# A change to a kernel

A Trainium2 kernel in raw Bass. Each change is traced through the code before it is run; then its result is given, and at the end why.

## The inputs

From the reference program:

~~~python
D_MODEL = 2048
BATCH = 1
SEQ = 256
DEPTH = 1
MEM_LEN = 256
GRID_W = 64
N_MIXERS = 4
GROUP_W = D_MODEL // N_MIXERS
ML_HEADS = 4
ML_DH = GROUP_W // ML_HEADS
ML_CHUNK = 64
ML_CONV = 3
HG_HEADS = 4
HG_DK = GROUP_W // HG_HEADS
HG_CHUNK = 16
FN_GROUPS = 4
FN_CH = GROUP_W // FN_GROUPS
NA_HEADS = 8
NA_DH = GROUP_W // NA_HEADS
NA_KH = 8
NA_KW = 16
XA_HEADS = 4
XA_DH = D_MODEL // XA_HEADS
MOE_GROUPS = 4
MOE_PER_GROUP = 8
MOE_EXPERTS = MOE_GROUPS * MOE_PER_GROUP
MOE_TOPK = 2
MOE_FF = D_MODEL // 4
MOE_BLOCK = 128
EPS = 1e-6
F32 = jnp.float32
IN_SIZES = (GROUP_W, GROUP_W, GROUP_W, GROUP_W, 4 * ML_HEADS,
            GROUP_W, GROUP_W, GROUP_W, GROUP_W, GROUP_W,
            GROUP_W,
            GROUP_W, GROUP_W, GROUP_W)
IN_W = 13 * GROUP_W + 4 * ML_HEADS
kernel_name = 'hybrid_parallel_heads_hmoe_encoder'
_drawn_inputs = setup_inputs
def setup_inputs(seed: int = 0) -> dict:
    key = jax.random.key(seed)
    ks = jax.random.split(key, 24)
    nrm = lambda k, shape, scale: jax.random.normal(k, shape, F32) * scale
    gain = lambda k, shape: 1.0 + 0.02 * jax.random.normal(k, shape, F32)
    gate_base = jnp.tile(jnp.concatenate([jnp.zeros((ML_HEADS,), F32), jnp.linspace(3.0, 6.0, ML_HEADS, dtype=F32)]), 2)
    dsc = D_MODEL ** -0.5
    return {
        'x': nrm(ks[0], (BATCH, SEQ, D_MODEL), 1.0),
        'mem': nrm(ks[1], (BATCH, MEM_LEN, D_MODEL), 1.0),
        'norm_mix': gain(ks[2], (DEPTH, D_MODEL)),
        'norm_cross': gain(ks[3], (DEPTH, D_MODEL)),
        'norm_ffn': gain(ks[4], (DEPTH, D_MODEL)),
        'norm_final': gain(ks[5], (D_MODEL,)),
        'norm_mem': gain(ks[6], (D_MODEL,)),
        'w_in': nrm(ks[7], (DEPTH, D_MODEL, IN_W), dsc),
        'mlstm_conv': nrm(ks[8], (DEPTH, ML_CONV, 2 * GROUP_W), ML_CONV ** -0.5),
        'mlstm_gate_bias': gate_base[None, :] + nrm(ks[9], (DEPTH, 4 * ML_HEADS), 0.1),
        'hgrn_lower_bound': nrm(ks[10], (DEPTH, GROUP_W), 0.1),
        'na_rpb': nrm(ks[11], (DEPTH, NA_HEADS, 2 * NA_KH - 1, 2 * NA_KW - 1), 0.05),
        'group_gain': gain(ks[12], (DEPTH, D_MODEL)),
        'w_out': nrm(ks[13], (DEPTH, D_MODEL, D_MODEL), dsc),
        'xa_wq': nrm(ks[14], (DEPTH, D_MODEL, D_MODEL), dsc),
        'xa_wk': nrm(ks[15], (DEPTH, D_MODEL, D_MODEL), dsc),
        'xa_wv': nrm(ks[16], (DEPTH, D_MODEL, D_MODEL), dsc),
        'xa_wo': nrm(ks[17], (DEPTH, D_MODEL, D_MODEL), dsc),
        'moe_router_group': nrm(ks[18], (DEPTH, D_MODEL, MOE_GROUPS), dsc),
        'moe_router_expert': nrm(ks[19], (DEPTH, D_MODEL, MOE_EXPERTS), dsc),
        'moe_w1': nrm(ks[20], (DEPTH, MOE_EXPERTS, D_MODEL, MOE_FF), dsc),
        'moe_w3': nrm(ks[21], (DEPTH, MOE_EXPERTS, D_MODEL, MOE_FF), dsc),
        'moe_w2': nrm(ks[22], (DEPTH, MOE_EXPERTS, MOE_FF, D_MODEL), MOE_FF ** -0.5),
    }
def setup_inputs(seed=0):
    import zlib
    import numpy as np
    out = dict(_drawn_inputs(seed))
    spreads = {}
    factors = {'norm_cross': 8.0, 'norm_final': 7.543, 'norm_mem': 8.0, 'na_rpb': 2.695, 'norm_ffn': 8.0}
    for name, (base, spread) in spreads.items():
        noise = np.random.default_rng([zlib.crc32(name.encode()), seed]).standard_normal(out[name].shape)
        drawn = base * np.exp(spread * noise) if base else spread * noise
        out[name] = jnp.asarray(drawn.astype(out[name].dtype))
    for name, factor in factors.items():
        out[name] = (out[name] * factor).astype(out[name].dtype)
    return out
~~~

## The kernel

This version passes the check below. Parts that the changes do not touch are left out, as marked.

~~~python
from contextlib import ExitStack
import numpy as np
import concourse.bass as bass
from concourse import mybir
ALU = mybir.AluOpType
ACT = mybir.ActivationFunctionType
AX = mybir.AxisListType
F32 = mybir.dt.float32
I32 = mybir.dt.int32
U32 = mybir.dt.uint32
U8 = mybir.dt.uint8
F32R = mybir.dt.float32r
P = 128
D = 2048
KT = D // P
T = 256
NT = T // P
GW = 512
NH = 4
CH = 4
NCH = KT // CH
# ... lines 22 to 24 left out
NG = 4
PG = NE // NG
# ... lines 27 to 34 left out
NA_H = 8
NA_D = 64
NA_KW = 16
RPB_R, RPB_C = 15, 31
# ... lines 39 to 42 left out
W_IN = [
# ... lines 44 to 49 left out
G_IN = len(W_IN)
G_WK, G_WV, G_WO, G_WQ, G_XO = G_IN, G_IN + 4, G_IN + 8, G_IN + 12, G_IN + 16
# ... lines 52 to 82 left out
    before = (c[:, None] < c[None, :]) * 1.0
# ... lines 84 to 101 left out
def flat(v):
    if len(v.shape) == 3:
        return v.rearrange("p a b -> p (a b)")
    return v.rearrange("p a b c -> p (a b c)")
# ... lines 106 to 109 left out
def program(nc, ins, out, dbg=None):
    dbg = dbg or {}
    with ExitStack() as ctx:
# ... lines 113 to 117 left out
        arena = Arena(sb("arena", [P, 202 * 256]))
        def at_r(name, kib, shape):
            return nc.alloc_sbuf_tensor_at(name, shape, F32R, offset=base + int(kib * 1024))
        ident = sb("ident", [P, P])
        cols = sb("cols", [P, 104])
        table = sb("table", [1, 128], I32)
        diag = sb("diag", [P, NT, P])
# ... lines 125 to 128 left out
        ps = ctx.enter_context(nc.psum_tensor("ps", [P, 8, 512], F32))
        h = arena(0, NT, D)
        ring_a = [arena(16 + 8 * i, CH, 512) for i in range(RING_A)]
        w_lo = [at_r(f"w_lo{i}", 16 + 8 * i, [P, CH, 512]) for i in range(RING_A)]
        w_hi = [[at_r(f"w_hi{n}{i}", kib + 4 * i, [P, CH // 2, 512]) for i in range(4)] for n, kib in enumerate((0, 168))]
        split = {G_IN: (at_r("x_hi", 64, [P, KT, T]), at_r("x_lo", 48, [P, KT, T])),
                 G_WO: (at_r("y_hi", 136, [P, KT, T]), at_r("y_lo", 64, [P, KT, T])),
                 G_WQ: (at_r("q_hi", 152, [P, KT, T]), at_r("q_lo", 48, [P, KT, T])),
                 G_XO: (at_r("o_hi", 136, [P, KT, T]), at_r("o_lo", 64, [P, KT, T]))}
        xT = arena(48, KT, T)
        memT = arena(64, KT, T)
        mem = arena(80, NT, D)
        y = mem
        kT = arena(96, KT, T)
        v = arena(112, NT, D)
        buf = {}
        buf["q"], buf["k"] = arena(128, NH, T), arena(132, NH, T)
        buf["mv"] = arena(136, NT, NH, P + 1)
        o = 140.25
        for n in ("mo", "hq", "hff", "hfb", "hi", "hg", "fu", "nq", "nk", "nv"):
# ... lines 149 to 156 left out
        mixc = arena(193.25, 7 * P + GRID_W)
        flipm, tri = mixc[:, 0:P], [mixc[:, P:2 * P], mixc[:, 2 * P:3 * P]]
# ... lines 159 to 164 stand in the diff
        lf = arena(126, 2, T, parts=NH)
        gb = arena(96, 2, T, parts=NH)
# ... lines 167 to 173 stand in the diff
        msw = [arena(110, 3, P), arena(120, 3, P)]
        marg = [arena(122, T), arena(123, T)]
# ... lines 176 to 200 left out
        before, ones, iota, iotap = (routec[:, 0:P], routec[:, P:2 * P], routec[:, 2 * P:2 * P + SLOTS],
                                     routec[:, 2 * P + SLOTS:])
# ... lines 203 to 221 left out
        fgain = arena(136, D)
        res = arena(144, NT, D)
        def bank(b, *shape):
            w = int(np.prod(shape))
            vv = ps[:, b, 0:w]
            if len(shape) == 2:
                return vv.rearrange("p (a b) -> p a b", b=shape[1])
            if len(shape) == 3:
# ... lines 230 to 241 stand in the diff
                  "xs_pe", "xs_max", "xs_p", "xs_diag", "xs_t", "xs_tev", "xs_o", "xs_oa", "xs_od",
                  "r_pe", "r_dve", "r_act", "g_pe", "g_act", "g_dve", "sg_pe", "sg_act", "tab_dve",
# ... lines 244 to 255 left out
        def dense_chunk(g, i):
            if g < G_IN:
                w, c0 = ins["w_in"][0], W_IN[g][2]
            else:
                base = G_IN + 4 * ((g - G_IN) // 4)
                w, c0 = ins[w_src[base]][0], 512 * (g - base)
            return w[i * CH * P:(i + 1) * CH * P, c0:c0 + 512].rearrange("(c p) n -> p c n", p=P)
# ... lines 263 to 265 left out
            return of_expert((g1, g3)[m], e).rearrange("(p k) n -> p k n", k=KT)[:, ECH * i:ECH * (i + 1), :]
        def down_chunk(e, i):
# ... lines 268 to 281 stand in the diff
                    if c >= RING_A:
                        sp.wait_ge(S["chunk_used"], c - RING_A + 1)
                    sp.dma_start(ring_a[i], dense_chunk(g, i)).then_inc(s_ring[i], 16)
            for g in range(4):
                load_dense(g)
                if g == 0:
# ... lines 288 to 293 stand in the diff
            for g in range(4, G_WO):
                load_dense(g)
            def load_up(e, n, m, i):
                if not (isinstance(n, int) and n == 0):
                    sp.wait_ge(S["up_used0" if m == 0 else "up_used1"], n * ECH + (i + 1 - ECH))
                sp.dma_start(ring_up[m][i], up_chunk(e, m, i)).then_inc(s_up[m][i], 16)
            def load_down(e, n, i):
                if not (isinstance(n, int) and n == 0):
                    sp.wait_ge(S["dn_used"], n * ECH + (i + 1 - ECH))
                sp.dma_start(ring_dn[i], down_chunk(e, i)).then_inc(s_dn[i], 16)
# ... lines 304 to 309 left out
            sp.wait_ge(S["chunk_used"], G_IN * NCH)
            sp.dma_start(h, ins["x"][0].rearrange("(j p) d -> p j d", p=P)).then_inc(S["x_in"], 16)
            for g in range(G_WO, G_XO + 4):
                load_dense(g)
            sp.wait_ge(S["xs_o"], XA_H)
            with nc.allow_non_contiguous_dma(reason="router columns"):
                sp.dma_start(wr[:, :, 0:NG], ins["moe_router_group"][0].rearrange("(c p) n -> p c n", p=P)).then_inc(S["wr_in"], 16)
                sp.dma_start(wr[:, :, NG:], ins["moe_router_expert"][0].rearrange("(c p) n -> p c n", p=P)).then_inc(S["wr_in"], 16)
            sp.dma_start(routec, ins["c_route"]).then_inc(S["route_in"], 16)
# ... lines 319 to 321 left out
            sp.wait_ge(S["chunk_used"], (G_XO + 4) * NCH)
# ... lines 323 to 326 left out
            sp.wait_ge(S["tab_dve"], 3)
# ... lines 328 to 332 left out
            sp.wait_ge(S["c_tp"], 1)
            sp.dma_start(fgain, ins["norm_final"].rearrange("(a d) -> a d", a=1).to_broadcast([P, D])).then_inc(S["fgain_in"], 16)
            for j in range(NT):
                sp.wait_ge(S["fin_dve"], j + 1)
                sp.dma_start(out[0, j * P:(j + 1) * P, :], res[:, j, :]).then_inc(S["out_done"], 16)
            sp.wait_ge(S["out_done"], 16 * NT)
        @block.gpsimd
        def _(pool):
# ... lines 341 to 352 left out
            for m in range(NA_H // 2 * NT):
# ... lines 354 to 360 left out
                for g in range(2):
                    r = 2 * j + 1 - g
                    for u in range(2):
                        hd = 2 * i + u
                        src = bass.AP(tensor=rpb.tensor, offset=rpb.offset + hd * RPB_R * RPB_C + (7 - r) * RPB_C - 48,
                                      ap=[[1, GRID_W], [RPB_C, 4], [1, GRID_W]])
                        pool.dma_start(nbias[m % 2][g * 64:(g + 1) * 64, u, :].rearrange("p (a w) -> p a w", w=GRID_W),
                                       src).then_inc(S["bias_in0" if m % 2 == 0 else "bias_in1"], 16)
        @block.tensor
        def _(pe):
# ... lines 371 to 382 left out
            def turn_split(n, src, scales, part=range(KT // 2)):
                for kk in part:
                    q = n * (KT // 2) + kk
                    if kk >= 4:
                        pe.wait_ge(S["ts_hi"], q - 3)
                        pe.wait_ge(S["ts_lo"], q - 3)
                    o_ = bank(4 + kk % 4, 2, NT, P)
                    for u in range(2):
                        for j in range(NT):
# ... lines 392 to 400 stand in the diff
                turn_(at, h, [ident[:]] * 2, part=(2 * n, 2 * n + 1))
            def dense_split(g, feature_major, act, part=range(NCH)):
                b0 = 2 * (g % 2)
                a_hi, a_lo = act
                for i in part:
                    if i == 0 and g >= 2:
                        pe.wait_ge(S["proj_a"], g - 1)
                        pe.wait_ge(S["proj_b"], g - 1)
                    n_split, hi_ring = split_chunk(g, i)
                    for c in range(CH):
                        k, half = i * CH + c, 2 * n_split + c // 2
                        if c % 2 == 0:
                            pe.wait_ge(S["w_lo"], half + 1)
                        hi, lo = hi_ring[half % 4][:, c % 2, :], w_lo[i][:, c, :]
                        if feature_major:
                            for n in range(4):
                                o_ = ps[:, b0 + n // 2, (n % 2) * T:(n % 2 + 1) * T]
                                cut = slice(n * P, (n + 1) * P)
                                mm(o_, hi[:, cut], a_hi[:, k, :], start=(k == 0 and n % 2 == 0), stop=False, skip_group_check=True)
                                mm(o_, hi[:, cut], a_lo[:, k, :], start=False, stop=False, skip_group_check=True)
                                last = mm(o_, lo[:, cut], a_hi[:, k, :], start=False, stop=(k == KT - 1), skip_group_check=True)
                        else:
                            for j in range(NT):
                                o_, rows_ = ps[:, b0 + j, :], slice(j * P, (j + 1) * P)
                                mm(o_, a_hi[:, k, rows_], hi, start=(k == 0), stop=False)
                                mm(o_, a_hi[:, k, rows_], lo, start=False, stop=False)
                                last = mm(o_, a_lo[:, k, rows_], hi, start=False, stop=(k == KT - 1))
                    last.then_inc(S["chunk_used"], 1)
# ... lines 429 to 445 left out
                                          start=(k == 0), stop=(k == KT - 1))
                    last.then_inc(S["chunk_used"], 1)
# ... lines 448 to 457 stand in the diff
                pe.wait_ge(S["gate_act"], 2)
                for j in range(NT):
                    for kind in range(4):
                        last = mm(bank(4, NT, 4, NH)[:, j, kind, :], gr[:, kind, j * P:(j + 1) * P], ident[0:NH, 0:NH],
                                  start=True, stop=True)
                last.then_inc(S["gate_pe"], 1)
                pe.wait_ge(S["cmix_in"], 16)
                pe.wait_ge(S["silu_act"], 2)
# ... lines 466 to 468 left out
                pe.wait_ge(S["gate_dve"], 4)
            def ml_scores(hd):
# ... lines 471 to 475 left out
                last.then_inc(S["ml_pe_s"], 1)
                for w in range(2):
                    last = mm(bank(6, 2, T)[:, w, :], selh[:, hd, :], gm[:, w, :], start=True, stop=True)
                last.then_inc(S["ml_pe_m"], 1)
            def ml_values(hd):
                for w in range(2):
# ... lines 482 to 485 left out
                    o_ = bank(7 if w == 0 else 5, NT, P + 1)
                    parts = [(0, 0, 0, True, True), (1, 1, 0, True, False), (1, 2, 1, False, True)] if w == 0 else \
                            [(0, 0, 0, True, False), (0, 1, 1, False, True), (1, 2, 1, True, True)]
# ... lines 489 to 510 stand in the diff
                if G_ML <= g < G_ML + NH:
                    ml_values(g - G_ML)
                if G_ML - 1 <= g < G_ML - 1 + NH:
                    ml_scores(g - G_ML + 1)
            pe.wait_ge(S["cdft_in"], 16)
            pe.wait_ge(S["proj_a"], G_IN)
            pe.wait_ge(S["proj_b"], G_IN)
# ... lines 518 to 526 left out
            pe.wait_ge(S["mem_in"], 16)
            pe.wait_ge(S["diag_dve"], 2)
# ... lines 529 to 542 left out
            pe.wait_ge(S["silu_act"], 4)
# ... lines 544 to 577 left out
            for m in range(NA_H // 2 * NT):
# ... lines 579 to 594 left out
                for u in range(2):
                    for s in range(NT):
                        last = mm(bank(5, 2, NT, P)[:, u, s, :], npr[:, u, s * P:(s + 1) * P], ident[:], start=True, stop=True)
# ... lines 598 to 600 left out
                if m >= 1:
                    pe.wait_ge(S["na_y"], 2 * m)
                for u in range(2):
                    for s in range(NT):
# ... lines 605 to 614 stand in the diff
            for i in range(NCH):
                pe.wait_ge(S["ts_lo"], 2 * KT // 2 + 2 * (i + 1))
                dense_split(G_WQ, True, split[G_WQ], part=[i])
                if i == 0:
                    group_turned(G_WO, 3, turn_split, 2)
            def xa_scores(hd):
                pe.wait_ge(S["proj_a"], G_WQ + hd + 1)
                pe.wait_ge(S["proj_b"], G_WQ + hd + 1)
# ... lines 623 to 687 left out
            mm(ps[0:1, 6, P:2 * P], ost, ident[:], start=True, stop=True).then_inc(S["r_pe"], 1)
# ... lines 689 to 767 left out
            nc.tensor.matmul(ps[:, 0, 0:P], ident[:], ident[:], start=True, stop=True).then_inc(S["c_tp"], 1)
# ... lines 769 to 792 left out
        def _(act):
            fn = nc.scalar.activation
            steps, calls = [0], [0]
            def step(ins_):
                steps[0] += 1
                ins_.then_inc(S["act_step"], 1)
# ... lines 799 to 808 stand in the diff
                act.wait_ge(S["var_dve"], calls[0])
                fn(st[:, 16:16 + w], st[:, 8:8 + w], ACT.Sqrt).then_inc(S["rs_act"], 1)
            def turned(n, dst, gain, part=range(KT // 2)):
                for kk in part[::2]:
                    act.wait_ge(S["tp_pe"], n * (KT // 2) + kk + 1)
                    for u in range(2):
                        k = 2 * kk + u
                        last = fn(dst[:, k, :], ps[:, 4 + kk % 4, u * T:(u + 1) * T], ACT.Copy, scale=cols[:, gain * KT + k:gain * KT + k + 1])
                    last.then_inc(S["tp_act"], 1)
            def turned_hi(n, dst, gain, part=range(KT // 2)):
                for kk in part:
                    act.wait_ge(S["ts_pe"], n * (KT // 2) + kk + 1)
                    for u in range(2):
                        k = 2 * kk + u
                        last = fn(dst[:, k, :], ps[:, 4 + kk % 4, u * T:(u + 1) * T], ACT.Copy, scale=cols[:, gain * KT + k:gain * KT + k + 1])
                    last.then_inc(S["ts_hi"], 1)
            def high(g, part):
                for i in part:
                    act.wait_ge(s_ring[i], 16 * (g + 1))
                    if g * NCH + i >= 2:
                        act.wait_ge(S["chunk_used"], g * NCH + i - 1)
                    n, hi_ring = split_chunk(g, i)
                    for u in range(2):
                        fn(hi_ring[(2 * n + u) % 4][:], ring_a[i][:, 2 * u:2 * u + 2, :], ACT.Copy).then_inc(S["w_hi"], 1)
            def dense_out(g, dst, scale=1.0):
                act.wait_ge(S["chunk_used"], NCH * (g + 1))
                fn(dst, ps[:, 2 * (g % 2), :] if len(dst.shape) == 2 else bank(2 * (g % 2), NH, P), ACT.Copy, scale=scale).then_inc(S["proj_a"], 1)
            def w_in_out(g, name, fm, _, scale):
                if name == "mv":
                    dst = buf[name][:, 0, :, 0:P]
                elif fm:
                    dst = flat(buf[name][:, 0:2, :])
# ... lines 841 to 846 stand in the diff
                    act.wait_ge(S["conv_dve"], 2)
                    fn(flat(buf["k"]), flat(buf["k"]), ACT.Silu).then_inc(S["silu_act"], 1)
                if g in (3, 4, 8):
# ... lines 850 to 852 left out
                    fn(flat(b_), flat(b_), ACT.Sigmoid if g == 3 else ACT.Silu).then_inc(S["silu_act"], 1)
                if g == 5:
                    act.wait_ge(S["gate_dve"], 2)
                    step(fn(gl, gt[:, 1::2, :], ACT.Abs))
                    step(fn(gl, gl, ACT.Exp, scale=-1.0))
# ... lines 858 to 874 stand in the diff
                    act.wait_ge(S["ml_arg"], 2 * hd + 2)
                    if hd >= 1:
                        act.wait_ge(S["ml_sw"], 2 * hd - 1 + w)
                    nm = bank(6, 2, T)[:, w, :]
                    tiles = [(marg[w], 0, 0), (nm, 1, 0), (marg[w], 1, 1)] if w == 0 else [(marg[w], 0, 0), (nm, 0, 1), (marg[w], 1, 1)]
                    for n, (src, j, u) in enumerate(tiles):
                        last = fn(mw[w][:, n, :], src[:, j * P:(j + 1) * P], ACT.Exp, bias=mlc[:, u, w, hd:hd + 1])
                    last.then_inc(S["ml_w"], 1)
            def ml_normaliser(hd):
                if hd >= 1:
                    act.wait_ge(S["ml_y"], hd)
                for w in range(2):
# ... lines 887 to 903 stand in the diff
            turned(0, memT, 3)
            act.wait_ge(S["fn_pe"], 2)
            fn(y[:, 0, 2 * GW:3 * GW], ps[:, 4, :], ACT.Copy).then_inc(S["fn_act"], 1)
            for w, name in enumerate(("hff", "hfb")):
                f = flat(buf[name])
# ... lines 909 to 911 left out
                fn(flat(htmp), f, ACT.Abs).then_inc(S["hp_act"], 1)
                act.wait_ge(S["hp_act"], 4 * w + 1)
                fn(flat(htmp), flat(htmp), ACT.Exp, scale=-1.0).then_inc(S["hp_act"], 1)
                act.wait_ge(S["hp_act"], 4 * w + 2)
                fn(flat(htmp), flat(htmp), ACT.Ln, bias=1.0).then_inc(S["hp_act"], 1)
                act.wait_ge(S["hp_dve"], w + 1)
                fn(f, flat(htmp), ACT.Exp).then_inc(S["hp_act"], 1)
            for _ in range(2):
                rsqrt(NT)
            for s in range(2 * HG_LEVELS):
                act.wait_ge(S["h_sub"], s + 1)
                fn(flat(he[s % 2]), flat(he[s % 2]), ACT.Exp).then_inc(S["h_exp"], 1)
# ... lines 924 to 927 left out
            fn(y[:, 0, GW:2 * GW], ps[:, 4, :], ACT.Copy).then_inc(S["h_oev"], 1)
            rsqrt(NT * NH)
            rsqrt(NT)
            for m in range(NA_H // 2 * NT):
# ... lines 932 to 938 left out
                if m >= 1:
                    act.wait_ge(S["na_o"], m)
                fn(npt.rearrange("p u s t -> p (u s t)"), ps[:, 5, :], ACT.Copy).then_inc(S["na_tev"], 1)
# ... lines 942 to 958 stand in the diff
            squares(h, arena(184, D))
            rsqrt(NT)
            def xa_exp(hd):
# ... lines 962 to 964 left out
                for j in range(NT):
                    fn(xp[hd][:, j, :], bank(4 + hd, NT, T)[:, j, :], ACT.Exp, bias=st[:, 52 + j:53 + j], scale=st[:, 62 + j:63 + j],
                       accum_out=st[:, 54 + j:55 + j]).then_inc(S["xs_p"], 1)
            def xa_turned(hd):
                act.wait_ge(S["xs_t"], hd + 1)
                fn(flat(xpt[hd]), ps[:, 4 + hd, :], ACT.Copy).then_inc(S["xs_tev"], 1)
            def xa_out_hi(hd):
                b0 = 2 * (hd % 2)
                act.wait_ge(S["xs_o"], hd + 1)
                fn(split[G_XO][0][:, 4 * hd:4 * hd + 4, :].rearrange("p c t -> p (c t)"), flat(ps[:, b0:b0 + 2, :]), ACT.Copy).then_inc(S["xs_oa"], 1)
# ... lines 975 to 1005 left out
            for k in range(0, KT, 2):
                act.wait_ge(S["g_pe"], k + 1)
                fn(xsT[:, k, 0:SLOTS], ps[:, 4 + k % 4, :], ACT.Copy, scale=ffn_gain[:, k:k + 1]).then_inc(S["g_act"], 1)
            act.wait_ge(S["sg_pe"], 1)
            fn(flat(selgT), flat(ps[:, 4:6, :]), ACT.Copy).then_inc(S["sg_act"], 1)
# ... lines 1011 to 1014 left out
            def up_out(n, m):
# ... lines 1016 to 1018 left out
                fn(up_ev[:, m, :], ps[:, m, :], ACT.Copy).then_inc(S["ev_g" if m == 0 else "ev_u"], 1)
            def silu(n):
# ... lines 1021 to 1023 left out
                fn(flat(sg), flat(bank(2, ECH, EB)), ACT.Silu).then_inc(S["e_sg"], 1)
            def down_out(n):
# ... lines 1026 to 1028 left out
                fn(dn_ev[0], ps[:, 4, :], ACT.Copy).then_inc(S["ev_a"], 1)
            def output(n, s):
# ... lines 1031 to 1033 left out
                fn(ysT[:, 0:8, bass.ds(s, EB)].rearrange("p (b c) t -> p b c t", b=2),
                   ps[:, 6, :].rearrange("p (c b t) -> p b c t", c=4, b=2), ACT.Copy).then_inc(S["e_ya"], 1)
# ... lines 1036 to 1063 left out
            for s in range(SLOTS // P):
                for kk in range(4):
                    if n % 2 == 0:
                        act.wait_ge(S["c_tp"], n + 2)
                        fn(ys[:, s, kk * 512:(kk + 1) * 512], ps[:, 4 + n % 4, :], ACT.Copy).then_inc(S["c_act"], 1)
                    n += 1
            for j in range(NT):
                act.wait_ge(S["c_add"], 4 * (j + 1))
                fn(arena(104, D), h[:, j, :], ACT.Square, accum_out=st[:, 0:1]).then_inc(S["sq_act"], 1)
                rsqrt(1)
        @block.vector
        def _(dve):
# ... lines 1076 to 1081 left out
            def rsqrt(w, inv):
                calls[0] += 1
                ss, var, root, r, t_ = st[:, 0:w], st[:, 8:8 + w], st[:, 16:16 + w], st[:, 24:24 + w], st[:, 32:32 + w]
                V.tensor_scalar(var, ss, inv, EPS, ALU.mult, ALU.add).then_inc(S["var_dve"], 1)
                dve.wait_ge(S["rs_act"], calls[0])
                step(V.reciprocal(r, root))
                step(V.tensor_tensor(t_, r, r, ALU.mult))
                step(V.scalar_tensor_tensor(t_, t_, -0.5, var, ALU.mult, ALU.mult))
                step(V.scalar_tensor_tensor(r, t_, 1.5, r, ALU.add, ALU.mult))
# ... lines 1091 to 1094 left out
            def row_scale():
                row_rms()
                for j in range(NT):
                    last = V.tensor_scalar(diag[:, j, :], ident[:], st[:, 24 + j:25 + j], None, ALU.mult)
                last.then_inc(S["diag_dve"], 1)
# ... lines 1100 to 1107 left out
            def turned_lo(n, dst, hi, gain, part=range(KT // 2)):
                for kk in part:
                    dve.wait_ge(S["ts_hi"], n * (KT // 2) + kk + 1)
                    for u in range(2):
                        k = 2 * kk + u
                        last = V.scalar_tensor_tensor(dst[:, k, :], ps[:, 4 + kk % 4, u * T:(u + 1) * T],
                                                      cols[:, gain * KT + k:gain * KT + k + 1], hi[:, k, :].bitcast(F32),
                                                      ALU.mult, ALU.subtract)
                    last.then_inc(S["ts_lo"], 1)
            def low(g, part):
                for i in part:
                    n, hi_ring = split_chunk(g, i)
                    for u in range(2):
                        dve.wait_ge(S["w_hi"], 2 * n + u + 1)
                        V.tensor_tensor(w_lo[i][:, 2 * u:2 * u + 2, :], ring_a[i][:, 2 * u:2 * u + 2, :],
                                        hi_ring[(2 * n + u) % 4][:].bitcast(F32), ALU.subtract).then_inc(S["w_lo"], 1)
            def dense_out(g, dst, scale=1.0):
                dve.wait_ge(S["chunk_used"], NCH * (g + 1))
                src = ps[:, 2 * (g % 2) + 1, :] if len(dst.shape) == 2 else bank(2 * (g % 2) + 1, NH, P)
                (V.tensor_copy(dst, src) if scale == 1.0 else V.tensor_scalar(dst, src, scale, None, ALU.mult)).then_inc(S["proj_b"], 1)
            def dense_add(g, n):
                dve.wait_ge(S["chunk_used"], NCH * (g + 1))
# ... lines 1130 to 1132 left out
            def group_norm(m):
# ... lines 1134 to 1140 left out
                last.then_inc(S["y_done"], 1)
            def w_in_out(g, name, fm, _, scale):
# ... lines 1143 to 1149 left out
                if g == 0:
                    dve.wait_ge(S["cmask_in"], 16)
                    step(V.tensor_copy(hmask.rearrange("p d l t -> p (d l t)"), hmask_f))
                if g == 1:
                    dve.wait_ge(S["proj_a"], 2)
                    dve.wait_ge(S["proj_b"], 2)
                    for n, (raw, dst) in enumerate((("mq", "q"), ("mk", "k"))):
# ... lines 1157 to 1162 left out
                            last = V.scalar_tensor_tensor(o_, i_, tap(0, c), o_, ALU.mult, ALU.add)
                        step(last)
                        for c in range(NH):
# ... lines 1166 to 1174 stand in the diff
                        last = V.tensor_scalar(gt[:, kind, :], ps[0:NH, 5 + kind // 2, (kind % 2) * T:(kind % 2 + 1) * T],
                                               gbias[:, kind:kind + 1], None, ALU.add)
                    last.then_inc(S["gate_dve"], 1)
                if g == 5:
                    dve.wait_ge(S["gate_dve"], 2)
                    dve.wait_ge(S["gate_act"], 1)
# ... lines 1181 to 1184 left out
                    step(V.tensor_tensor(gr[:, 0:2, :], gt[:, 0::2, :], gb, ALU.subtract))
# ... lines 1186 to 1188 left out
                    V.tensor_scalar(gm, gm, -1.0, None, ALU.mult).then_inc(S["gate_dve"], 1)
            dve.wait_ge(S["eye_in"], 16)
# ... lines 1191 to 1199 stand in the diff
                for w in range(2):
                    if hd >= 1:
                        dve.wait_ge(S["ml_w"], 2 * hd - 1 + w)
                    V.tensor_tensor(marg[w].rearrange("p (j t) -> p j t", j=NT), bank(6, 2, NT, P)[:, w], bc_mid(tri[w], NT),
                                    ALU.add).then_inc(S["ml_arg"], 1)
                dve.wait_ge(S["ml_pe_s"], hd + 1)
# ... lines 1206 to 1215 left out
            def ml_output(hd):
# ... lines 1217 to 1219 left out
                for j in range(NT):
                    step(V.tensor_scalar(mt_, bank(7, NT, P + 1)[:, j, 0:P], rden[:, 0, j:j + 1], None, ALU.mult))
                    last = V.scalar_tensor_tensor(yml[:, j, hd * P:(hd + 1) * P], bank(5, NT, P + 1)[:, j, 0:P], rden[:, 1, j:j + 1],
                                                  mt_, ALU.mult, ALU.add)
                    if j == 0:
# ... lines 1225 to 1234 stand in the diff
                    dve.wait_ge(S["gate_dve"], 4)
                    dve.wait_ge(S["cmix_in"], 16)
                if G_ML < g <= G_ML + NH:
# ... lines 1238 to 1244 stand in the diff
            turned(0, memT, 3)
            dve.wait_ge(S["ml_y"], NH)
            dve.wait_ge(S["silu_act"], 3)
# ... lines 1248 to 1250 left out
            dve.wait_ge(S["proj_a"], G_IN)
            dve.wait_ge(S["proj_b"], G_IN)
            step(V.memset(hone, 1.0))
            for w, name in enumerate(("hff", "hfb")):
# ... lines 1255 to 1257 left out
                V.tensor_tensor(flat(htmp), flat(he[w]), f, ALU.subtract).then_inc(S["hp_dve"], 1)
# ... lines 1259 to 1265 left out
            V.tensor_tensor(flat(hqk[1]), flat(buf["hff"]), flat(buf["hfb"]), ALU.add).then_inc(S["hp_dve"], 1)
# ... lines 1267 to 1269 left out
            dve.wait_ge(S["y_done"], 1)
            group_norm(2)
            def halves(x, half):
                vv = flat(x).rearrange("p (b u t) -> p b u t", u=2, t=half)
                return vv[:, :, 0, :], vv[:, :, 1, :]
            def decay(s):
# ... lines 1276 to 1281 left out
                if w == 0:
                    V.tensor_tensor(e0_, mid, b0_, ALU.subtract)
                    V.tensor_tensor(e1_, b1_, mid, ALU.subtract).then_inc(S["h_sub"], 1)
                else:
                    V.tensor_tensor(e0_, b0_, mid, ALU.subtract)
                    V.tensor_tensor(e1_, mid, b1_, ALU.subtract).then_inc(S["h_sub"], 1)
# ... lines 1288 to 1295 left out
            def scores(s):
# ... lines 1297 to 1300 left out
                if lev == HG_LEVELS - 1:
                    o_ = decay_to[:, w, :, P:2 * P] if w == 0 else decay_to[:, w, :, 0:P]
                    V.tensor_copy(o_, bank(b0, NH, P)).then_inc(S["h_cp"], 1)
# ... lines 1304 to 1307 left out
            dve.wait_ge(S["silu_act"], 4)
# ... lines 1309 to 1326 left out
            dve.wait_ge(S["y_done"], 2)
# ... lines 1328 to 1336 left out
            dve.wait_ge(S["silu_act"], 5)
            step(V.tensor_tensor(yh, yh, buf["hg"], ALU.mult))
            group_norm(1)
            for m in range(NA_H // 2 * NT):
# ... lines 1341 to 1353 left out
                dve.wait_ge(S["na_o"], m + 1)
                for u in range(2):
                    c0 = 3 * GW + (2 * i + u) * NA_D
                    V.tensor_scalar(y[:, j, c0:c0 + NA_D], bank(6, 2, NA_D)[:, u, :], st[:, 44 + u:45 + u], None, ALU.mult).then_inc(S["na_y"], 1)
                if m in NA_OUT:
                    n = NA_OUT[m]
# ... lines 1360 to 1370 stand in the diff
                        dense_add(g0 + n - 1, n - 1)
                    if n >= 2:
# ... lines 1373 to 1379 stand in the diff
            row_rms()
            step(V.tensor_scalar(st[:, 62:64], st[:, 24:26], XA_D ** -0.5, None, ALU.mult))
            def xa_max(hd):
# ... lines 1383 to 1385 left out
                step(V.tensor_reduce(st[:, 52:54], bank(4 + hd, NT, T), AX.X, ALU.max))
# ... lines 1387 to 1395 left out
            def xa_out_lo(hd):
# ... lines 1397 to 1399 left out
                V.tensor_tensor(heads(split[G_XO][1]), flat(ps[:, b0:b0 + 2, :]), heads(split[G_XO][0]).bitcast(F32),
                                ALU.subtract).then_inc(S["xs_od"], 1)
# ... lines 1402 to 1440 left out
            for g in range(NG):
                for j in range(NT):
                    src = logit[:, j, NG + PG * g:NG + PG * (g + 1)]
# ... lines 1444 to 1456 left out
            V.tensor_tensor(vdif, fmax8[:, :, 1], fmax8[:, :, 0], ALU.subtract).then_inc(S["r_dve"], 1)
# ... lines 1458 to 1616 left out
~~~

## The check

Each version is built for the chip and then run in the instruction-level simulator with its race detector on. The run must end, and the outputs must be finite and agree with the reference within bounds. A version can fail by a data race, a semaphore race, a deadlock, NaN or inf, wrong values, a read of memory that it has not written, or a refusal by the build. The simulator fills memory that was never written with NaN and refuses most reads of bytes that still belong to an earlier tile.

## Change 1, to the kernel above

~~~diff
--- before.py
+++ after.py
@@ -159,6 +159,7 @@
         selh = mixc[0:NH, 3 * P:7 * P].rearrange("p (h t) -> p h t", h=NH)
         win = mixc[:, 7 * P:]
         wg = arena(197, KT, 16)
+        wg_hi, wg_lo = at_r("wg_hi", 198.5, [P, KT, 16]), at_r("wg_lo", 199.5, [P, KT, 16])
         rows = arena(198, P)
         gt = arena(120, NH, T, parts=NH)
         gl = arena(124, 2, T, parts=NH)
@@ -167,7 +168,7 @@
         gr = arena(98, NH, T, parts=NH)
         gm = arena(102, 2, T, parts=NH)
         gone = arena(104, T)
-        gtok = arena(105, NT, 16)
+        g16 = arena(105, T, parts=16)
         gbias = st[0:NH, 56:60]
         mlc = arena(106, NT, 4, NH)
         mw = [arena(107, 3, P), arena(108.5, 3, P)]
@@ -230,12 +231,12 @@
                 return vv.rearrange("p (a b c) -> p a b c", b=shape[1], c=shape[2])
             return vv
         S = {}
-        for n in ["x_in", "mem_in", "eye_in", "rows_in", "cmix_in", "cdft_in", "cmask_in", "wg_in", "gbias_in",
+        for n in ["x_half0", "x_half1", "x_in", "mem_in", "eye_in", "rows_in", "cmix_in", "cdft_in", "cmask_in", "wg_in", "gbias_in",
                   "bias_in0", "bias_in1", "route_in", "wr_in", "fgain_in", "ffn_in", "out_done",
                   "chunk_used", "proj_a", "proj_b", "act_step", "dve_step", "pool_step",
                   "sq_act", "var_dve", "rs_act", "diag_dve", "tp_pe", "tp_act", "tp_dve", "ts_pe", "ts_hi", "ts_lo",
                   "w_hi", "w_lo", "cols_pe", "cols_act",
-                  "conv_dve", "silu_act", "gate_pe", "gate_dve", "gate_act", "ml_pe_s", "ml_pe_m", "ml_arg",
+                  "conv_dve", "silu_act", "wg_hi", "wg_lo", "gate_pe", "gate_dve", "gate_act", "ml_pe_s", "ml_pe_m", "ml_arg",
                   "ml_w", "ml_sw", "ml_pv", "ml_den", "ml_y", "fn_pe", "fn_act", "fn_dve",
                   "hp_act", "hp_dve", "h_sub", "h_exp", "h_mulq", "h_mulk", "h_pe", "h_cp", "h_o", "h_oev",
                   "na_s", "na_m", "na_max", "na_p", "na_r", "na_t", "na_tev", "na_o", "na_y", "y_done",
@@ -268,14 +269,14 @@
             return of_expert(g2, e).rearrange("(p c) d -> p c d", c=ECH)[:, i, :]
         @block.sync
         def _(sp):
+            for j in range(NT):
+                sp.dma_start(h[:, j, :], ins["x"][0, j * P:(j + 1) * P, :]).then_inc(S["x_half0" if j == 0 else "x_half1"], 16)
             sp.dma_start(ident[:], ins["c_eye"]).then_inc(S["eye_in"], 16)
             for n, name in enumerate(["norm_mix", "norm_cross", "norm_ffn", "norm_mem", "group_gain"]):
                 src = ins[name] if name == "norm_mem" else ins[name][0]
                 sp.dma_start(rows[n * KT:(n + 1) * KT, :], src.rearrange("(k p) -> k p", p=P)).then_inc(S["rows_in"], 16)
             sp.dma_start(rows[80:104, :], ins["mlstm_conv"][0].rearrange("t (c p) -> (t c) p", p=P)).then_inc(S["rows_in"], 16)
-            sp.dma_start(h, ins["x"][0].rearrange("(j p) d -> p j d", p=P)).then_inc(S["x_in"], 16)
             sp.dma_start(ffn_gain[:], ins["norm_ffn"][0].rearrange("(p k) -> p k", k=KT)).then_inc(S["ffn_in"], 16)
-            sp.dma_start(mem, ins["mem"][0].rearrange("(j p) d -> p j d", p=P)).then_inc(S["mem_in"], 16)
             def load_dense(g):
                 for i in range(NCH):
                     c = g * NCH + i
@@ -288,6 +289,7 @@
                     with nc.allow_non_contiguous_dma(reason="gate columns"):
                         sp.dma_start(wg, ins["w_in"][0][:, G_COL:G_COL + 16].rearrange("(c p) n -> p c n", p=P)).then_inc(S["wg_in"], 16)
                         sp.dma_start(gbias, ins["mlstm_gate_bias"][0].rearrange("(k h) -> h k", h=NH)).then_inc(S["gbias_in"], 16)
+                    sp.dma_start(mem, ins["mem"][0].rearrange("(j p) d -> p j d", p=P)).then_inc(S["mem_in"], 16)
                     sp.dma_start(mixc, ins["c_mix"]).then_inc(S["cmix_in"], 16)
                     sp.dma_start(arena(188.25, 5 * 256), ins["c_dft"]).then_inc(S["cdft_in"], 16)
                     sp.dma_start(hmask_f, ins["c_masks"]).then_inc(S["cmask_in"], 16)
@@ -392,9 +394,9 @@
                             k = 2 * kk + u
                             last = mm(o_[:, u, j, :], src[:, j, k * P:(k + 1) * P], scales[j], start=True, stop=True)
                     last.then_inc(S["ts_pe"], 1)
-            def turned_split(n):
-                pe.wait_ge(S["ts_hi"], (n + 1) * (KT // 2))
-                pe.wait_ge(S["ts_lo"], (n + 1) * (KT // 2))
+            def turned_split(n, chunk):
+                pe.wait_ge(S["ts_hi"], n * (KT // 2) + CH // 2 * (chunk + 1))
+                pe.wait_ge(S["ts_lo"], n * (KT // 2) + CH // 2 * (chunk + 1))
             def group_turned(g0, n, turn_, at):
                 pe.wait_ge(S["proj_a"], g0 + n + 1)
                 pe.wait_ge(S["proj_b"], g0 + n + 1)
@@ -448,10 +450,17 @@
             pe.wait_ge(S["eye_in"], 16)
             pe.wait_ge(S["rows_in"], 16 * 6)
             mm(ps[:, 0, 0:104], rows[0:104, :], ident[0:104, 0:104], start=True, stop=True).then_inc(S["cols_pe"], 1)
-            pe.wait_ge(S["x_in"], 16)
+            for j in range(NT):
+                pe.wait_ge(S["x_half0" if j == 0 else "x_half1"], 16)
+            pe.wait_ge(S["cols_act"], 1)
             pe.wait_ge(S["diag_dve"], 1)
-            turn_split(0, h, [diag[:, j, :] for j in range(NT)])
-            turned_split(0)
+            x_scales = [diag[:, j, :] for j in range(NT)]
+            turn_split(0, h, x_scales, part=range(4))
+            for i in range(NCH):
+                turned_split(0, i)
+                dense_split(0, W_IN[0][1], split[G_IN], part=[i])
+                if i < 2:
+                    turn_split(0, h, x_scales, part=(2 * i + 4, 2 * i + 5))
             q, k_ml = buf["q"], buf["k"]
             def ml_gates():
                 pe.wait_ge(S["gate_dve"], 3)
@@ -489,22 +498,22 @@
                     for j, tile, u, a, z in parts:
                         last = mm(o_[:, j, :], msw[w][:, tile, :], buf["mv"][:, u, hd, :], start=a, stop=z)
                     last.then_inc(S["ml_pv"], 1)
-            pe.wait_ge(S["cols_act"], 1)
             for g, (name, fm, _, _) in enumerate(W_IN):
-                dense_split(g, fm, split[G_IN])
+                if g >= 1:
+                    dense_split(g, fm, split[G_IN])
                 if g == 3:
-                    pe.wait_ge(S["wg_in"], 16)
-                    for j in range(NT):
-                        for k in range(KT):
-                            for n, part in enumerate(split[G_IN]):
-                                last = mm(bank(4, NT, 16)[:, j, :], part[:, k, j * P:(j + 1) * P].bitcast(F32), wg[:, k, :],
-                                          start=(k == 0 and n == 0), stop=(k == KT - 1 and n == 1))
+                    pe.wait_ge(S["wg_lo"], 1)
+                    x_hi, x_lo = split[G_IN]
+                    for k in range(KT):
+                        mm(ps[0:16, 4, 0:T], wg_hi[:, k, :], x_hi[:, k, :], start=(k == 0), stop=False)
+                        mm(ps[0:16, 4, 0:T], wg_hi[:, k, :], x_lo[:, k, :], start=False, stop=False)
+                        last = mm(ps[0:16, 4, 0:T], wg_lo[:, k, :], x_hi[:, k, :], start=False, stop=(k == KT - 1))
                     last.then_inc(S["gate_pe"], 1)
+                if g == 4:
                     pe.wait_ge(S["gate_dve"], 1)
                     for kind in range(4):
-                        for j in range(NT):
-                            last = mm(ps[0:NH, 5 + kind // 2, (kind % 2) * T + j * P:(kind % 2) * T + (j + 1) * P],
-                                      gtok[:, j, kind * NH:(kind + 1) * NH], ident[:], start=True, stop=True)
+                        last = mm(ps[0:NH, 5 + kind // 2, (kind % 2) * T:(kind % 2 + 1) * T],
+                                  ident[0:16, kind * NH:(kind + 1) * NH], g16, start=True, stop=True)
                     last.then_inc(S["gate_pe"], 1)
                 if g == G_ML - 1:
                     ml_gates()
@@ -605,10 +614,17 @@
                         last = mm(bank(6, 2, NA_D)[:, u, :], npt[:, u, s, :], buf["nv"][:, s, (2 * i + u) * NA_D:(2 * i + u + 1) * NA_D],
                                   start=(s == 0), stop=(s == NT - 1))
                 last.then_inc(S["na_o"], 1)
-            pe.wait_ge(S["y_done"], 4)
-            turn_split(1, y, [ident[:]] * 2)
-            turned_split(1)
-            for n in range(4):
+            pe.wait_ge(S["y_done"], 3)
+            pe.wait_ge(S["na_y"], 16)
+            turn_split(1, y, [ident[:]] * 2, part=range(4))
+            for i in range(NCH):
+                turned_split(1, i)
+                dense_split(G_WO, False, split[G_WO], part=[i])
+                if i == 1:
+                    pe.wait_ge(S["y_done"], 4)
+                if i < 2:
+                    turn_split(1, y, [ident[:]] * 2, part=(2 * i + 4, 2 * i + 5))
+            for n in range(1, 4):
                 dense_split(G_WO + n, False, split[G_WO])
                 if n >= 1:
                     group_turned(G_WO, n - 1, turn_split, 2)
@@ -799,10 +815,14 @@
                 act.wait_ge(S["act_step"], steps[0])
             def sqrt_table():
                 fn(st[:, 60:61], ident[:, 0:1], ACT.Sqrt)
-            def squares(src, to=None):
+            def squares(src, to=None, halves=()):
                 sqrt_table()
                 to = flat(ps[:, 0:4, :]) if to is None else to
+                for name in halves[:1]:
+                    act.wait_ge(S[name], 16)
                 step(fn(to, src[:, 0, :], ACT.Square, accum_out=st[:, 0:1]))
+                for name in halves[1:]:
+                    act.wait_ge(S[name], 16)
                 fn(to, src[:, 1, :], ACT.Square, accum_out=st[:, 1:2]).then_inc(S["sq_act"], 1)
             def rsqrt(w):
                 calls[0] += 1
@@ -841,6 +861,9 @@
                 else:
                     dst = buf[name][:, 0, :]
                 dense_out(g, dst, scale)
+                if g == 0:
+                    act.wait_ge(S["wg_in"], 16)
+                    fn(wg_hi[:], wg, ACT.Copy).then_inc(S["wg_hi"], 1)
                 if g == 2:
                     act.wait_ge(S["conv_dve"], 1)
                     fn(flat(buf["q"]), flat(buf["q"]), ACT.Silu).then_inc(S["silu_act"], 1)
@@ -858,17 +881,17 @@
                     fn(gl, gl, ACT.Ln, bias=1.0).then_inc(S["gate_act"], 1)
                     act.wait_ge(S["gate_dve"], 3)
                     fn(gr[:, 2:4, :], gr[:, 2:4, :], ACT.Exp, scale=-1.0).then_inc(S["gate_act"], 1)
+            act.wait_ge(S["eye_in"], 16)
+            squares(h, flat(ps[:, 4:8, :]), ("x_half0", "x_half1"))
+            rsqrt(NT)
             act.wait_ge(S["cols_pe"], 1)
             fn(cols[:], ps[:, 0, 0:104], ACT.Copy).then_inc(S["cols_act"], 1)
             act.wait_ge(S["cols_act"], 1)
-            act.wait_ge(S["x_in"], 16)
-            squares(h)
-            rsqrt(NT)
-            act.wait_ge(S["mem_in"], 16)
-            act.wait_ge(S["diag_dve"], 1)
-            squares(mem)
-            turned_hi(0, split[G_IN][0], 0)
-            rsqrt(NT)
+            high(0, (0,))
+            turned_hi(0, split[G_IN][0], 0, part=range(4))
+            high(0, (1,))
+            turned_hi(0, split[G_IN][0], 0, part=range(4, 8))
+            high(0, (2, 3))
             def ml_decays(hd):
                 act.wait_ge(S["ml_pe_m"], hd + 1)
                 for w in range(2):
@@ -887,17 +910,22 @@
                     act.wait_ge(S["ml_pv"], 2 * hd + w + 1)
                     fn(st[:, 44 + 2 * w:46 + 2 * w], bank(7 if w == 0 else 5, NT, P + 1)[:, :, P], ACT.Abs).then_inc(S["ml_den"], 1)
             for g in range(G_IN + 1):
-                if g < G_IN:
+                if 1 <= g < G_IN:
                     high(g, (0, 1))
                 if g >= 1:
                     w_in_out(g - 1, *W_IN[g - 1])
+                if g == 1:
+                    act.wait_ge(S["mem_in"], 16)
+                    act.wait_ge(S["ts_lo"], KT // 2)
+                    squares(mem, flat(ps[:, 4:8, :]))
+                    rsqrt(NT)
                 if g == G_ML:
                     act.wait_ge(S["gate_dve"], 4)
                 if G_ML < g <= G_ML + NH:
                     ml_normaliser(g - G_ML - 1)
                 if G_ML <= g < G_ML + NH:
                     ml_decays(g - G_ML)
-                if g < G_IN:
+                if 1 <= g < G_IN:
                     high(g, (2, 3))
             act.wait_ge(S["fn_pe"], 1)
             fn(fa[:, 0].rearrange("p g c n -> p (g c n)"), flat(ps[:, 4:6, :]), ACT.Copy).then_inc(S["fn_act"], 1)
@@ -942,17 +970,25 @@
                 if m in NA_OUT:
                     n = NA_OUT[m]
                     dense_out(G_WV + n, v[:, 0, GW * n:GW * (n + 1)])
+            act.wait_ge(S["na_o"], NA_H // 2 * NT)
+            act.wait_ge(S["na_y"], 16)
+            high(G_WO, (0,))
+            turned_hi(1, split[G_WO][0], 4, part=range(4))
+            high(G_WO, (1,))
+            turned_hi(1, split[G_WO][0], 4, part=(4, 5))
             rsqrt(NT)
-            turned_hi(1, split[G_WO][0], 4)
-            def groups(g0, turned_, *args):
-                for n in range(5):
+            high(G_WO, (2,))
+            turned_hi(1, split[G_WO][0], 4, part=(6, 7))
+            high(G_WO, (3,))
+            def groups(g0, turned_, *args, first=0):
+                for n in range(first, 5):
                     if n < 4:
                         high(g0 + n, (0, 1))
                     if n >= 2:
                         turned_(*args, part=range(2 * n - 4, 2 * n - 2))
                     if n < 4:
                         high(g0 + n, (2, 3))
-            groups(G_WO, turned_hi, 2, split[G_WQ][0], 1)
+            groups(G_WO, turned_hi, 2, split[G_WQ][0], 1, first=1)
             high(G_WQ, (0, 1))
             turned_hi(2, split[G_WQ][0], 1, part=range(6, 8))
             high(G_WQ, (2, 3))
@@ -1166,9 +1202,13 @@
                             o_, i_ = buf[dst][:, c, 0:T - 1], buf[raw][:, c, 1:T]
                             last = V.scalar_tensor_tensor(o_, i_, tap(2, c), o_, ALU.mult, ALU.add)
                         last.then_inc(S["conv_dve"], 1)
+                if g == 2:
+                    dve.wait_ge(S["wg_hi"], 1)
+                    V.tensor_tensor(wg_lo[:], wg, wg_hi[:].bitcast(F32), ALU.subtract).then_inc(S["wg_lo"], 1)
                 if g == 3:
                     dve.wait_ge(S["gate_pe"], 1)
-                    V.tensor_copy(gtok, bank(4, NT, 16)).then_inc(S["gate_dve"], 1)
+                    V.tensor_copy(g16, ps[0:16, 4, 0:T]).then_inc(S["gate_dve"], 1)
+                if g == 4:
                     dve.wait_ge(S["gbias_in"], 16)
                     dve.wait_ge(S["gate_pe"], 2)
                     for kind in range(4):
@@ -1191,9 +1231,11 @@
             V.tensor_tensor(stack[:], ident[:, 0:EB], ident[:, EB:2 * EB], ALU.add).then_inc(S["stack_dve"], 1)
             row_scale()
             dve.wait_ge(S["cols_act"], 1)
-            turned_lo(0, split[G_IN][1], split[G_IN][0], 0)
-            dve.wait_ge(S["ts_pe"], 8)
-            row_scale()
+            low(0, (0,))
+            turned_lo(0, split[G_IN][1], split[G_IN][0], 0, part=range(4))
+            low(0, (1,))
+            turned_lo(0, split[G_IN][1], split[G_IN][0], 0, part=range(4, 8))
+            low(0, (2, 3))
             den, rden = st[:, 44:48].rearrange("p (w j) -> p w j", w=2), st[:, 48:52].rearrange("p (w j) -> p w j", w=2)
             def ml_weights(hd):
                 dve.wait_ge(S["ml_pe_m"], hd + 1)
@@ -1225,10 +1267,13 @@
                         step(last)
                 last.then_inc(S["ml_y"], 1)
             for g in range(G_IN + 1):
-                if g < G_IN:
+                if 1 <= g < G_IN:
                     low(g, (0, 1))
                 if g >= 1:
                     w_in_out(g - 1, *W_IN[g - 1])
+                if g == 1:
+                    dve.wait_ge(S["ts_pe"], KT // 2)
+                    row_scale()
                 if g == G_ML:
                     dve.wait_ge(S["gate_pe"], 3)
                     V.tensor_copy(mlc.rearrange("p j k h -> p (j k h)"), ps[:, 4, 0:NT * 4 * NH]).then_inc(S["gate_dve"], 1)
@@ -1238,7 +1283,7 @@
                     ml_output(g - G_ML - 1)
                 if G_ML <= g < G_ML + NH:
                     ml_weights(g - G_ML)
-                if g < G_IN:
+                if 1 <= g < G_IN:
                     low(g, (2, 3))
             dve.wait_ge(S["fn_pe"], 1)
             V.tensor_copy(fa[:, 1].rearrange("p g c n -> p (g c n)"), flat(ps[:, 6:8, :])).then_inc(S["fn_dve"], 1)
@@ -1360,11 +1405,17 @@
                     dense_out(G_WV + n, v[:, 1, GW * n:GW * (n + 1)])
             dve.wait_ge(S["na_y"], 16)
             dve.wait_ge(S["y_done"], 3)
+            low(G_WO, (0,))
+            turned_lo(1, split[G_WO][1], split[G_WO][0], 4, part=range(4))
+            low(G_WO, (1,))
+            turned_lo(1, split[G_WO][1], split[G_WO][0], 4, part=(4, 5))
             group_norm(3)
-            turned_lo(1, split[G_WO][1], split[G_WO][0], 4)
-            dve.wait_ge(S["x_in"], 32)
-            def add_groups(g0, turned_, *args):
-                for n in range(5):
+            low(G_WO, (2,))
+            turned_lo(1, split[G_WO][1], split[G_WO][0], 4, part=(6, 7))
+            low(G_WO, (3,))
+            dve.wait_ge(S["x_in"], 16)
+            def add_groups(g0, turned_, *args, first=0):
+                for n in range(first, 5):
                     if n < 4:
                         low(g0 + n, (0, 1))
                     if n >= 1:
@@ -1373,7 +1424,7 @@
                         turned_(*args, part=range(2 * n - 4, 2 * n - 2))
                     if n < 4:
                         low(g0 + n, (2, 3))
-            add_groups(G_WO, turned_lo, 2, split[G_WQ][1], split[G_WQ][0], 1)
+            add_groups(G_WO, turned_lo, 2, split[G_WQ][1], split[G_WQ][0], 1, first=1)
             low(G_WQ, (0, 1))
             turned_lo(2, split[G_WQ][1], split[G_WQ][0], 1, part=range(6, 8))
             low(G_WQ, (2, 3))
~~~

### Trace

1. The hunks, in order.
- Views: `wg_hi` at 198.5 KiB and `wg_lo` at 199.5 KiB (1 KiB each). `gtok` becomes `g16`, 16 partitions by 256 fp32, at 105 KiB.
- Semaphores: `x_half0`, `x_half1`, `wg_hi`, `wg_lo`.
- SP: x loads first, in halves. `mem` loads after the group 0 chunks.
- PE: `turned_split(n, chunk)`. Group 0 is interleaved with the x turn (banks 4 to 7 and 0, 1). The gate projection becomes split fp32r matmuls into bank 4, with the selection moved to g == 4. The `G_WO` group is interleaved with the y turn.
- ACT: `squares` takes halves and banks 4 to 7. `high(0, ...)` moves before and between the `turned_hi(0)` parts. The squares of mem move to g == 1. `G_WO` gets the same interleave.
- DVE: mirrored `low`, `turned_lo`, `wg_lo`, `g16` and `row_scale` changes. The `x_in` wait falls from 32 to 16.

2. Space and names. `mixc` holds 960 floats from 193.25, ending at 197; `wg` covers 197 to 198 and `rows` 198 to 198.5. `wg_hi` covers 198.5 to 199.5 and `wg_lo` 199.5 to 200.5, inside 202. `g16` covers 105 to 106, between `gone` (104 to 105) and `mlc` (106). The printed views leave the ranges of `wg_hi` and `wg_lo` free; `g16`, like `gtok` before it, lies inside `kT` (96 to 112), which is filled only after the w_in groups.

3. Gate path. ACT writes `wg_hi` after `wait_ge(S["wg_in"], 16)`. DVE waits for `wg_hi` 1, writes `wg_lo` and increments; PE waits for `wg_lo` 1, which covers both. The output `ps[0:16, 4, 0:T]` is 1 KiB in one bank, with `start` only at k = 0. The selection contracts 16 rows of `ident` with `g16`, after `gate_dve` 1. M = 4 and N = 256 fit one bank. Each kind's `start=True` clears bits only, and no kind accumulates onto another. `gate_pe` still reaches 2 before the bias add. This closes.

4. Can group 0 deadlock? PE turns kk 0 to 3. Chunk 0 needs `ts_hi` and `ts_lo` at 2 and `w_lo` at 2. ACT runs `high(0,(0,))` then kk 0 to 3; DVE runs `low(0,(0,))` then kk 0 to 3. PE then does chunk 0 and turns kk 4 and 5, needing `ts_*` at 1 and 2. Chunk 1 needs `ts_*` at 4 and `w_lo` at 4, given by `high(0,(1,))` and `low(0,(1,))`, which stand before the turns of 4 to 7. PE then turns 6 and 7. `high(0,(2,3))` needs `chunk_used` at 1 and 2. No cycle.

5. Banks 4 to 7 as scratch. The first `squares` runs before PE can pass `diag_dve` 1, which descends from `sq_act`. The second waits for `ts_lo` 8, so DVE has read every turned bank; ACT's own reads precede it on its in-order queue, and `ts_lo` also follows `ts_hi` 8. The next PE write of bank 4 waits for `wg_lo`, which DVE gives after the second `row_scale`. This closes.

6. `diag` reuse: the second `row_scale` runs after `dve.wait_ge(S["ts_pe"], KT // 2)`, so all eight x turns have read it. Matmuls complete in program order, as the Trainium skill's TensorE page states. Closed.

7. `x_in`: the two early loads moved to `x_half0` and `x_half1`, leaving only the reload on `x_in`, so 16 is its full count.

8. What memory does the early `high(0,(0,))` write? `h = arena(0, NT, D)` spans 0 to 16 KiB: j = 0 is 0 to 8, j = 1 is 8 to 16. The first hi ring has `kib` 0 and slots of 4 KiB: `w_hi[0][0..3]` at 0, 4, 8 and 12. That is exactly h. The second ring is at 168 to 184.

9. Which ring does `split_chunk(0, i)` return? Its body is left out, so the printed layout has to settle what it can. The reload of h waits for `S["chunk_used"]` at `G_IN * NCH`, that is, until every w_in chunk has been consumed. That wait fits w_in chunks held in h's bytes. From `G_WO` on h is the live residual, so ring 168 serves there. Ring 168 cannot serve the late w_in groups: the ten buffers start at 140.25, and at 4 KiB each `nq`, `nk` and `nv` fill 168.25 to 180.25. So ring 0 has its use in the w_in groups. Nothing printed gives group 0 a different ring.

10. Under that reading, group 0, chunk 0: n = 0, slots 0 and 1, bytes 0 to 8 KiB, all of `h[:, 0, :]`. ACT issues it after `cols_act`, waiting only for `s_ring[0]` 16; the `chunk_used` wait is skipped because 0 < 2. PE meanwhile passes `diag_dve` 1 and runs `turn_split(0, h, x_scales, part=range(4))`, reading `src[:, j, k * P:(k + 1) * P]` for k 0 to 7. No wait in `high` names `ts_pe`, and PE's waits on `cols_act` and `diag_dve` do not cover the later ACT copy. Write and read are unordered.

11. Next trip: `high(0,(1,))` writes slots 2 and 3, 8 to 16 KiB, all of `h[:, 1, :]`. ACT's latest wait is `ts_pe` 4. PE still has to read k 8 to 15 of both halves for kk 4 to 7; PE's turn of kk 4 and 5 waits only for `w_lo` 2 and `ts_*`. Again unordered, and the late turns would see weights in place of x. In the earlier order `turned_hi(0, ...)` waited for `ts_pe` up to 8 before any `high(0)`, which covered every PE read of h. The diff removes that cover.

12. `G_WO` interleave. Ring 168 overlaps `nq`, `nk` and `nv`; ACT waits for `na_o` 8 and `na_y` 16 before `high(G_WO,(0,))`, which covers the attention reads. y columns: kk 0 to 3 cover groups 0 and 1, kk 4 and 5 group 2, kk 6 and 7 group 3. PE takes the first three after `y_done` 3 and the last after `y_done` 4. The `rsqrt` of `group_norm(3)` stands in matching places on ACT and DVE. The group norm's scratch is in left-out lines.

13. Weighing. Gates, scratch banks, `diag`, `x_in` and the wait graph close. The leading fault is step 10: ACT's copy of group 0 weights into 0 to 8 KiB against PE's reads of h, with a second instance in step 11. It rests on group 0 using the ring at 0 KiB, which the buffer map and the reload wait support although `split_chunk` is unseen. The detector should report this before any values are compared, so the forecast is a data race at the start of the in-projection.

Verdict before the run: it fails with a data race (chance of passing: 17 in 100).

### Result

The version failed with a data race.

~~~text
RaceCondition: Single-core race (core 0)
READ(arena) without proper synchronization with prior op WRITE(w_hi00_53) which is Activation instruction #6, but this READ is only synchronized with Activation instructions through #5.
Prior Instruction I-6309 : ACT Activation wait:S[ring_a0]>=16 out=[dt.float32r@w_hi00_53_set:[[1024, 128], [1, 1024]]] in=[dt.float32@arena_set+4096:[[51712, 128], [1, 1024]], 0, 1, 0] func=ActivationFunctionType.Copy  update:S[w_hi]++1
Current Instruction I-614 :  PE Matmult wait:S[diag_dve]>=1 out=[dt.float32@ps_set+2048:[[4096, 128], [1, 128]]] in=[dt.float32@diag_set:[[256, 128], [1, 128]], dt.float32@arena_set:[[51712, 128], [1, 128]]] start_tensor_calc=True stop_tensor_calc=True tile_size=(128, 128) tile_position=(0, 0) 
~~~

## Trying a fix

Step 10 found it: `w_hi00_53`, written by ACT on `ring_a0` 16, covers `h[:, 0, :]`, which PE reads after `diag_dve` 1 (output `ps_set+2048`, bank 4). Chunk 0 needs bytes outside h; chunk 1, step 11's case, must follow every x turn.

~~~diff
--- before.py
+++ after.py
@@ -132,4 +132,5 @@
         w_lo = [at_r(f"w_lo{i}", 16 + 8 * i, [P, CH, 512]) for i in range(RING_A)]
         w_hi = [[at_r(f"w_hi{n}{i}", kib + 4 * i, [P, CH // 2, 512]) for i in range(4)] for n, kib in enumerate((0, 168))]
+        w_first = [at_r(f"w_first{i}", 96 + 4 * i, [P, CH // 2, 512]) for i in range(2)]
         split = {G_IN: (at_r("x_hi", 64, [P, KT, T]), at_r("x_lo", 48, [P, KT, T])),
                  G_WO: (at_r("y_hi", 136, [P, KT, T]), at_r("y_lo", 64, [P, KT, T])),
@@ -410,4 +411,6 @@
                         pe.wait_ge(S["proj_b"], g - 1)
                     n_split, hi_ring = split_chunk(g, i)
+                    if g == 0 and i == 0:
+                        hi_ring = w_first
                     for c in range(CH):
                         k, half = i * CH + c, 2 * n_split + c // 2
@@ -460,6 +463,6 @@
                 turned_split(0, i)
                 dense_split(0, W_IN[0][1], split[G_IN], part=[i])
-                if i < 2:
-                    turn_split(0, h, x_scales, part=(2 * i + 4, 2 * i + 5))
+                if i == 0:
+                    turn_split(0, h, x_scales, part=range(4, 8))
             q, k_ml = buf["q"], buf["k"]
             def ml_gates():
@@ -849,4 +852,6 @@
                         act.wait_ge(S["chunk_used"], g * NCH + i - 1)
                     n, hi_ring = split_chunk(g, i)
+                    if g == 0 and i == 0:
+                        hi_ring = w_first
                     for u in range(2):
                         fn(hi_ring[(2 * n + u) % 4][:], ring_a[i][:, 2 * u:2 * u + 2, :], ACT.Copy).then_inc(S["w_hi"], 1)
@@ -890,7 +895,6 @@
             high(0, (0,))
             turned_hi(0, split[G_IN][0], 0, part=range(4))
-            high(0, (1,))
             turned_hi(0, split[G_IN][0], 0, part=range(4, 8))
-            high(0, (2, 3))
+            high(0, (1, 2, 3))
             def ml_decays(hd):
                 act.wait_ge(S["ml_pe_m"], hd + 1)
@@ -1154,4 +1158,6 @@
                 for i in part:
                     n, hi_ring = split_chunk(g, i)
+                    if g == 0 and i == 0:
+                        hi_ring = w_first
                     for u in range(2):
                         dve.wait_ge(S["w_hi"], 2 * n + u + 1)
@@ -1234,7 +1240,6 @@
             low(0, (0,))
             turned_lo(0, split[G_IN][1], split[G_IN][0], 0, part=range(4))
-            low(0, (1,))
             turned_lo(0, split[G_IN][1], split[G_IN][0], 0, part=range(4, 8))
-            low(0, (2, 3))
+            low(0, (1, 2, 3))
             den, rden = st[:, 44:48].rearrange("p (w j) -> p w j", w=2), st[:, 48:52].rearrange("p (w j) -> p w j", w=2)
             def ml_weights(hd):
~~~

Chunk 0 now uses 96 to 104 KiB, where the printed `gb`, `gr` and `gm` come into use only with the gates. Chunks 1 to 3 enter h's bytes after ACT has waited for `ts_pe` 8. PE's turns need `ts_hi` and `ts_lo` only to 4, so no cycle forms. A left-out early user of 96 to 104 KiB, or hidden scratch reached by the `G_WO` interleave, could still race; passing is somewhat more likely than not. Chance of passing: 62 in 100.

The patched version passed the check.

One sentence of the try is too wide: `w_hi00_53` is one 4 KiB slot and covers only the first half of `h[:, 0, :]`; with slot 1, chunk 0's copies cover all of it. The pass confirms that the x turns and the weight copies no longer meet, and that 96 to 104 KiB was free at that time, which the try could only guess from printed views; the patched version was not run on a chip. The patch cures the fault. "Chunk 0 needs bytes outside h" holds only while turns stay behind chunk 0; its copy could also have waited for all eight turns. The patch gives up part of the interleave: `kk` 6 and 7 are turned before chunk 1, and chunk 1's halves are prepared after all turns. Moving DVE's `low(0, (1,))` was not tested alone.

## Why change 1 failed

The deciding rule comes from the code and the message: a reused buffer may be written only when every read that needs its old contents is ordered before the write, directly or through other waits. In the earlier kernel the whole `turned_hi(0, ...)`, with its `ts_pe` waits up to 8, stood before any `high(0, ...)`.

Beyond the reported pair, chunk 0 needs `w_lo` 2, which follows `w_hi` 2, so in the failing version the turns of `kk` 4 to 7 read weights in `h[:, 0, :]` on every schedule (not run).

On a chip. The version would be harmed too: the Trainium skill's architecture page calls unsynchronised engine accesses a real hazard, and the code's own order overwrites x.

The trace in hindsight. The forecast was right. Step 10 decided it and names the reported pair; the message confirms the assumption of steps 8 to 10 about `split_chunk`, whose body is left out. Step 11 is partly false: "Again unordered" holds for `kk` 4 and 5 against slots 2 and 3. Slots 0 and 1 precede all turns of `kk` 4 to 7 through `w_lo` 2, and slots 2 and 3 precede `kk` 6 and 7 through `w_lo` 4, so those reads surely get weights. The pass of the patched version leaves steps 3, 5 to 7 and 12 without a fault the check can see; step 4's wait order was altered in part by the patch.

To carry over. When a write to a reused buffer is moved earlier, map the byte ranges it covers and check that every read that needs the old contents of those bytes is still ordered before it, directly or through other waits.
